# A change to a kernel

A Trainium2 kernel in raw Bass. Each change is traced through the code before it is run; then its result is given, and at the end why.

## The inputs

From the reference program:

~~~python
D_MODEL = 1024
BATCH = 1
SEQ = 1024
DEPTH = 2
DEC_BATCH = 8
DEC_SEQ = 4
PAST_LEN = 1024
PAGE_SIZE = 128
N_MIXERS = 2
N_META = 16
EPS = 1e-6
NEG_INF = -1e30
N_HEADS = 16
HEAD_DIM = D_MODEL // N_HEADS
N_KV_HEADS = 4
GROUP = N_HEADS // N_KV_HEADS
ATT_WIDTH = N_HEADS * HEAD_DIM
KV_WIDTH = N_KV_HEADS * HEAD_DIM
WINDOW = 128
ATT_BLOCK = 128
N_BUCKETS = 32
MAX_DISTANCE = 128
M_PROJ_FACTOR = 2
M_INNER = M_PROJ_FACTOR * D_MODEL
M_HEADS = 4
M_HEAD_DIM = M_INNER // M_HEADS
CONV_WIDTH = 4
MLSTM_CHUNK = 64
kernel_name = 'hybrid_swa_mlstm_meta_decode_step'
~~~

The reference program's inputs, by name, type and shape:

~~~text
x_prompt: float32 [1, 1024, 1024]
x_sample: float32 [8, 4, 1024]
cache_swa_k: float32 [1, 8, 128, 4, 64]
cache_swa_v: float32 [1, 8, 128, 4, 64]
cache_swa_meta_k: float32 [1, 8, 16, 4, 64]
cache_swa_meta_v: float32 [1, 8, 16, 4, 64]
state_mlstm_c: float32 [1, 8, 4, 512, 512]
state_mlstm_n: float32 [1, 8, 4, 512]
state_mlstm_m: float32 [1, 8, 4]
state_mlstm_conv: float32 [1, 8, 3, 2048]
meta_tokens: float32 [16, 1024]
rel_bias: float32 [32, 16]
norm_w: float32 [2, 1024]
swa_w_in: float32 [1, 1024, 2560]
swa_q_norm: float32 [1, 64]
swa_k_norm: float32 [1, 64]
swa_sinks: float32 [1, 16]
swa_w_out: float32 [1, 1024, 1024]
mlstm_w_in: float32 [1, 1024, 6144]
mlstm_conv_w: float32 [1, 4, 2048]
mlstm_conv_b: float32 [1, 2048]
mlstm_wq: float32 [1, 4, 512, 512]
mlstm_wk: float32 [1, 4, 512, 512]
mlstm_wv: float32 [1, 4, 512, 512]
mlstm_w_gates: float32 [1, 6144, 8]
mlstm_b_gates: float32 [1, 8]
mlstm_head_norm: float32 [1, 2048]
mlstm_skip: float32 [1, 2048]
mlstm_w_out: float32 [1, 2048, 1024]
~~~

## The kernel

This version passes the check below. Parts that the changes do not touch are left out, as marked.

~~~python
import numpy as np
import concourse.bass as bass
from concourse import mybir
F32 = mybir.dt.float32
F32R = mybir.dt.float32r
ALU = mybir.AluOpType
ACT = mybir.ActivationFunctionType
AX = mybir.AxisListType
D = 1024
SEQ = 1024
DECB = 8
DECT = 4
META = 16
NH = 16
HD = 64
KVH = 4
WIN = 128
NBK = 32
INNER = 2048
MH = 4
MD = 512
CW = 4
EPS = 1e-6
NEG = -1e30
P = 128
# ... lines 26 to 32 stand in the diff
RBAND = 384
RMETA = 144
RROW = RBAND + RMETA + META
KEYS = META + 2 * WIN
# ... lines 37 to 42 stand in the diff
    @property
    def v(self):
        return self.a + self.g * self.U if self.U else self.a
    def __add__(self, k):
        return Idx(self.a + k, self.g, self.U)
    def div(self, k):
        assert self.U % k == 0
        return self.a // k + self.g * (self.U // k) if self.U else self.a // k
    def mod(self, k):
        assert self.U % k == 0
        return self.a % k
def sweep(eng, start, n, U, step, peel=1, tail=0):
    turns = n // U
    end = turns - tail
    for j in range(peel * U):
        step(Idx(start + j))
    if end - peel > 1:
        with eng.Fori(peel, end) as g:
            for u in range(U):
                step(Idx(start + u, g, U))
    else:
        end = peel
    for j in range(end * U, n):
        step(Idx(start + j))
def due(n):
    n = n.v if isinstance(n, Idx) else n
    return max(n, 0) if isinstance(n, int) else n
def wait_apart(eng, sem, n):
    n = n.v if isinstance(n, Idx) else n
    if not isinstance(n, int):
        n = eng.to_reg(n)
        eng.wait_ge(sem, 1)
    eng.wait_ge(sem, due(n))
def diagonal_onehot():
    def bucket(d):
        d = np.maximum(d, 0)
        nf = np.maximum(d, 1).astype(np.float32)
        large = 16 + (np.log(nf / np.float32(16)) / np.float32(np.log(8.0)) * 16).astype(np.int32)
# ... lines 81 to 91 left out
def build(nc, a, o):
    sems = {}
    sem_suffix = ['']
    def sem(name):
        if name not in sems:
            sems[name] = nc.alloc_semaphore(name + sem_suffix[0])
        return sems[name]
    BASE = 1152
    def sb(name, shape, off, dt=F32):
        assert BASE + off + 4 * int(np.prod(shape[1:])) <= 229368, name
        return nc.alloc_sbuf_tensor_at("sb_" + name, shape, dt, offset=BASE + off)
    def scratch(name, shape):
        return nc.dram_tensor("scratch_" + name, shape, F32, kind="Internal").ap()
    def dram(ap, offset, pattern):
        return bass.AP(tensor=ap.tensor, offset=offset, ap=pattern)
    cur = [0]
    def const(name, shape):
        n = 4 * int(np.prod(shape[1:]))
        t = sb(name, shape, cur[0])
        cur[0] += -(-n // 32) * 32
        return t
    ident = const("ident", [P, P])
    ones = const("ones", [P, P])
    headsum = const("headsum", [P, P])
    epsc = const("epsc", [P, 1])
    vrow = const("vrow", [P, P])
    vcol = const("vcol", [P, P])
    nrow = const("nrow", [2, P])
    qkw = const("qkw", [P, 2])
    normw = vcol[:, 0:16].rearrange("p (l k) -> p l k", l=2)
    hvec = const("hvec", [P, 7, 4])
    convw_h = hvec[:, 0:4, :]
    convb_h, hnorm_h, skip_h = hvec[:, 4, :], hvec[:, 5, :], hvec[:, 6, :]
    relb = const("relb", [NBK + 1, NH])
    onehot_at = cur[0]
    onehot = const("onehot", [NBK + 1, RROW])
    rtab = const("rtab", [NH, RROW])
    sinkc = const("sinkc", [NH, 1])
    sinkv = const("sinkv", [P, 1])
    headsel = const("headsel", [NH, P])
    wg = const("wg", [P, 12, 2 * MH])
    brow = const("brow", [P, 1])
    WB = 8704
    assert cur[0] <= WB
    NSLOT = 3
    SLOT = KT * P * 4
    wraw = [sb(f"wraw{i}", [P, KT * P], WB + i * SLOT) for i in range(NSLOT)]
    whi = [sb(f"whi{i}", [P, KT * P], WB + (NSLOT + i) * SLOT, F32R) for i in range(NSLOT)]
    wlo = [sb(f"wlo{i}", [P, KT * P], WB + (2 * NSLOT + i) * SLOT, F32R) for i in range(NSLOT)]
# ... lines 141 to 147 stand in the diff
    xT = tiles("xT", KT, 16)
    M0 = BIG + 28 * TB
    xtok = [sb(f"xtok{i}", [P, D], M0 + i * 4 * D) for i in range(3)]
    sq = [tiles(f"sq{i}", 1, 36 + i) for i in range(2)]
    rb = [tiles(f"rb{i}", 1, 38 + i) for i in range(2)]
    xsq = [tiles(f"xsq{k}", 1, 33 + k if k < 7 else 28) for k in range(KT)]
    RB = 223872
    rbn = sb("rbn", [P, TP], RB)
    at = [BIG]
    def abuf(name, shape):
        t = sb(name, shape, at[0])
        at[0] += -(-4 * int(np.prod(shape[1:])) // 32) * 32
        assert at[0] <= BIG + 16 * TB
        return t
    bias = abuf("bias", [P, NH, KEYS])
    V0 = BIG + 26 * TB
    prob = [abuf(f"prob{i}", [P, 4, KEYS]) for i in range(3)] + [sb("prob3", [P, 4, KEYS], V0)]
    probm = [abuf(f"probm{i}", [P, 64]) for i in range(2)]
    probT = [abuf(f"probT{i}", [P, 8 * P]) for i in range(2)]
    probTm = [abuf(f"probTm{i}", [64, P]) for i in range(2)]
    og = [sb(f"og{i}", [P, 2, P], V0 + 4352 + 2048 + 1024 * i) for i in range(2)]
    ksw = abuf("ksw", [P, 2, NPR])
    vtok = abuf("vtok", [P, NBLK + 2, 256])
    vbd = abuf("vbd", [64, KVH, 256])
    S0 = [BIG + 36 * TB]
    def sbuf2(name, shape):
        t = sb(name, shape, S0[0])
        S0[0] += -(-4 * int(np.prod(shape[1:])) // 32) * 32
        return t
    ktok = sbuf2("ktok", [P, 3, 256])
    sinkb = sbuf2("sinkb", [P, NH])
    nsink = sbuf2("nsink", [P, NH])
    sinks = sbuf2("sinks", [P, 2])
    stat = sbuf2("stat", [P, 4, 6, 4])
    kc = [sbuf2(f"kc{i}", [P, 256]) for i in range(2)]
    vc = [sbuf2(f"vc{i}", [P, 256]) for i in range(2)]
    kmt = [sbuf2(f"kmt{i}", [META, 256]) for i in range(2)]
# ... lines 185 to 189 left out
    probS = [sb(f"probS{i}", [P, SKEYS], BIG + 15 * TB + 608 * i) for i in range(2)]
    pts = [sb(f"pts{i}", [P, 3, P], BIG + 15 * TB + 1216 + 1536 * i) for i in range(2)]
# ... lines 192 to 194 left out
    probM = sb("probM", [META, NH, META], BIG + 17408)
    assert S0[0] <= RB
    probMT = sb("probMT", [META, NH, META], BIG + 17408 + 4352)
# ... lines 198 to 200 left out
    acc, acc1 = tiles("acc", 1, 26), tiles("acc1", 1, 27)
    PARTS = [slice(0, 2 * GRP), slice(2 * GRP, TP)]
# ... lines 203 to 206 left out
    st = [tiles(f"st{i}", 1, 34 + i) for i in range(3)]
    xc = [tiles(f"xc{i}", 1, 37 + i) for i in range(2)]
    X0 = BIG + 39 * TB
    XPR = CW - 1 + NPR
    xr = [sb(f"xr{i}", [P, XPR + DECB * (CW - 1 + DECT) + 1], X0 + 4416 * i) for i in range(2)]
    assert X0 + 2 * 4416 <= RB
    cstate = sb("cstate", [P, 16, DECB * (CW - 1)], onehot_at)
    ctail = sb("ctail", [P, 16, 27], onehot_at + 1536)
    crow = sb("crow", [DECB * (CW - 1), INNER], BIG + 31 * TB)
    orow = sb("orow", [27, INNER], BIG + 8 * TB)
    x1T = tiles("x1T", KT, 0)
    uh, ul = tiles("uh", 4, 8, F32R), tiles("ul", 4, 12, F32R)
    R0 = [BIG + 16 * TB]
    def rbuf(name, shape, dt=F32):
        t = sb(name, shape, R0[0], dt)
# ... lines 222 to 247 left out
    abc = rbuf("abc", [P, NPR])
    ROWS = R0[0]
    rown = [sb(f"row{i}", [(MH, MH, MH, MH, MH, 2 * MH, P)[i], ICOL], ROWS + 4352 * i) for i in range(7)]
    gi, lf, cb, mm_, msk, fi, rs = rown
    fx = fi[0:MH, :]
# ... lines 253 to 260 left out
    ybuf = [sb(f"ybuf{i}", [P, NBLK, P], R0[0] + 4096 * i) for i in range(2)]
# ... lines 262 to 273 left out
    qz = sb("qz", [P, DECB * (4 * NSM + DECT)], onehot_at)
# ... lines 275 to 279 left out
    ytok = [sb(f"ytok{i}", [P, D], ROWS + 4096 * i) for i in range(2)]
    ps = [nc.alloc_psum_tensor(f"ps{i}", [P, 3, 512], F32) for i in range(2)]
    pm = [nc.alloc_psum_tensor(f"pm{i}", [P, 512], F32) for i in range(2)]
    xT_d = scratch("xT", [KT, P, TP])
    x1T_d = scratch("x1T", [KT, P, TP])
    krow_d = scratch("krow", [MH, ICOL])
    vnew_d = scratch("vnew", [DECB, DECT, 256])
    q_d, k_d, v_d = (scratch(n, [MH * 4, P, TP]) for n in "qkv")
    ga_d, gb_d = scratch("ga", [MH * 4, P, TP]), scratch("gb", [MH * 4, P, TP])
# ... lines 289 to 307 left out
    def product(pe, n, mt, k, c, ah, al, mid=None, made=None, groups=(0, 1, 2), ends=True):
# ... lines 309 to 313 left out
        for kk in range(k):
            if made is not None:
                pe.wait_ge(sem("rms_lo"), made + kk + 1)
            for i, (w, x) in enumerate(((H, ah), (H, al), (L, ah))):
                for g in groups:
                    last = pe.matmul(ps[s][:, g, 0:GRP], w[:, kk, c * P:(c + 1) * P],
                                     x[:, kk, g * GRP:(g + 1) * GRP],
# ... lines 321 to 334 left out
    def norm_sum(pe, total, l, g):
# ... lines 336 to 339 left out
        pe.matmul(pm[g % 2][:, 0:GRP], ones[:, :], total[:, 0, g * GRP:(g + 1) * GRP], start=True, stop=True)\
            .then_inc(sem("norm_mm"), 1)
    def norm_root(act, l):
        act.preload_act_table_set(LOG_EXP)
        for g in range(3):
            act.wait_ge(sem("norm_mm"), 3 * l + g + 1)
            act.activation(rbn[:, g * GRP:(g + 1) * GRP], pm[g % 2][:, 0:GRP], ACT.Ln, bias=epsc[:, 0:1], scale=1.0 / D)\
# ... lines 347 to 349 left out
    def scaled(dve, dst, s, g0, g1):
        return dve.tensor_tensor(dst, ps[s][:, g0:g1, 0:GRP],
                                 rbn[:, g0 * GRP:g1 * GRP].rearrange("p (g c) -> p g c", c=GRP), ALU.mult)
# ... lines 353 to 358 left out
    def hn_pe(pe, m, g):
# ... lines 360 to 362 left out
        pe.wait_ge(sem("hn_ln"), due(seq - 1))
        pe.matmul(pm[(3 * m.mod(2) + g) % 2][:, 0:GRP], headsum[:, :],
                  sq[m.mod(2)][:, 0, g * GRP:(g + 1) * GRP], start=True, stop=True)\
            .then_inc(sem("hn_grp"), 1)
    def hn_act(act, m):
# ... lines 368 to 370 left out
        for g in range(3):
            act.wait_ge(sem("hn_grp"), due(3 * m.v + g + 1))
            act.activation(r[:, 0, g * GRP:(g + 1) * GRP], pm[(3 * m.mod(2) + g) % 2][:, 0:GRP], ACT.Ln,
                           bias=epsc[:, 0:1], scale=1.0 / HD).then_inc(sem("hn_ln"), 1)
        act.wait_ge(sem("hn_ln"), due(3 * m.v + 3))
# ... lines 376 to 384 left out
    def keys_of(kv, f):
        return kqv[:, 0:2, 0:NPR] if kv % 2 == f else ksw[:, :, :]
    def att_scores(pe, s):
        kv, blk = s.mod(4), s.div(4)
        first = isinstance(blk, int) and blk == 0
        pe.wait_ge(sem("s_read"), due(s))
        for g in range(4):
# ... lines 392 to 395 left out
            if first:
# ... lines 397 to 402 left out
    def att_softmax_dve(dve, s):
# ... lines 404 to 407 left out
        for j in range(2):
            last = dve.scalar_tensor_tensor(prob[q][:, 2 * j:2 * j + 2, :], ps[j][:, 0:2, 0:KEYS], HD ** -0.5,
                                            bias[:, 4 * kv + 2 * j:4 * kv + 2 * j + 2, :], ALU.mult, ALU.add)
# ... lines 411 to 419 left out
        dve.tensor_tensor(stat[:, q, 3, :], stat[:, q, 1, :], sinkb[:, H], ALU.add).then_inc(sem("a_done"), 1)
# ... lines 421 to 427 left out
    def att_den(dve, s):
        q = s.mod(4)
        dve.wait_ge(sem("e_done"), due(s + 1))
        dve.tensor_tensor(stat[:, q, 4, :], stat[:, q, 2, :], stat[:, q, 3, :], ALU.add).then_inc(sem("den"), 1)
# ... lines 432 to 532 left out
    def meta_dve(dve):
        dve.wait_ge(sem("m_scores"), 1)
        for f in range(2):
            mm = dve.scalar_tensor_tensor(
# ... lines 537 to 539 left out
                ALU.mult, ALU.add)
# ... lines 541 to 551 left out
        dve.tensor_reduce(mstat[:, 32:48], probM[:, :, :], AX.X, ALU.add).then_inc(sem("m_v"), 1)
        dve.wait_ge(sem("m_v"), 6)
        dve.tensor_tensor(mstat[:, 32:48], mstat[:, 32:48], mstat[:, 16:32], ALU.add).then_inc(sem("m_v"), 1)
# ... lines 555 to 585 left out
    def samp_queries_dve(dve, b):
        q = b.mod(2)
        dve.wait_ge(sem("sa_scores"), due(b + (-1)))
        c = bass.ds(NPR + b.v * DECT, DECT)
# ... lines 590 to 624 left out
    def samp_softmax_dve(dve, b):
        q = b.mod(2)
        st = sstat[:, q, :]
        dve.wait_ge(sem("sa_scores"), due(b + 1))
        dve.wait_ge(sem("sa_pt"), due(b + (-1)))
        dve.scalar_tensor_tensor(probS[q][:, :], pm[q][:, 256:256 + SKEYS], HD ** -0.5, biasS[:, :], ALU.mult, ALU.add)\
            .then_inc(sem("sa_biased"), 1)
        dve.wait_ge(sem("sa_biased"), due(b + 1))
        dve.tensor_reduce(st[:, 0:1], probS[q][:, :], AX.X, ALU.max).then_inc(sem("sa_max"), 1)
        dve.wait_ge(sem("sa_max"), due(b + 1))
        dve.scalar_tensor_tensor(st[:, 1:2], st[:, 0:1], -1.0, sinks[:, 1:2], ALU.mult, ALU.min).then_inc(sem("sa_nmax"), 1)
    def samp_exp(act, b):
        q = b.mod(2)
        st = sstat[:, q, :]
        act.wait_ge(sem("sa_nmax"), due(b + 1))
        act.activation(probS[q][:, :], probS[q][:, :], ACT.Exp, bias=st[:, 1:2], accum_out=st[:, 2:3])
        act.activation(st[:, 3:4], sinks[:, 0:1], ACT.Exp, bias=st[:, 1:2]).then_inc(sem("sa_exp"), 1)
# ... lines 642 to 666 left out
    def samp_out_dve(dve, b):
        q = b.mod(2)
        st = sstat[:, q, :]
        dve.wait_ge(sem("sa_exp"), due(b + 1))
        dve.tensor_tensor(st[:, 4:5], st[:, 2:3], st[:, 3:4], ALU.add).then_inc(sem("sa_den"), 1)
        dve.wait_ge(sem("sa_den"), due(b + 1))
        dve.reciprocal(st[:, 5:6], st[:, 4:5]).then_inc(sem("sa_rden"), 1)
# ... lines 674 to 676 left out
        dve.tensor_scalar(obS[q][:, :], pm[q][:, 0:HD], st[:, 5:6], None, ALU.mult).then_inc(sem("sa_out"), 1)
# ... lines 678 to 681 left out
    def samp_gate(dve, b):
        q = b.mod(2)
        dve.wait_ge(sem("sa_ot"), due(b + 1))
        for f in range(2):
            r = slice(64 * f, 64 * f + 64)
            for kv in range(KVH):
                src = pm[q][0:HD, P + 32 * kv:P + 32 * kv + 16].rearrange("d (a f t) -> d a f t", f=2, t=DECT)[:, :, f, :]
                last = dve.tensor_tensor(ogS[r, 2 * kv:2 * kv + 2, bass.ds(b.v * DECT, DECT)], src,
                                         gate[r, 2 * kv:2 * kv + 2, bass.ds(NPR + b.v * DECT, DECT)], ALU.mult)
# ... lines 691 to 727 left out
    def x1_evict(dve, j, part, split=True):
        n, c = NS0 + KT * part + j, PARTS[part]
        x = xres[j % 2][:, 0, c]
        src = ps[j % 2][:, 2 * part:2 * part + 2 - part, 0:GRP]
        dve.wait_ge(sem("ps_full"), n + 1)
        dve.wait_ge(sem(f"xres{j % 2}"), 64 * part + 16 * (j // 2) + 16)
        xv = x.rearrange("p (g c) -> p g c", c=GRP)
        dve.tensor_tensor(xv, src, xv, ALU.add).then_inc(sem("x1_done"), 1)
# ... lines 736 to 745 left out
    def x1_square(gp, j, part):
# ... lines 747 to 749 left out
        if j == 0:
            gp.tensor_tensor(acc[:, 0, c], x, x, ALU.mult).then_inc(sem("x1_sq"), 1)
# ... lines 752 to 756 left out
        gp.tensor_tensor(acc[:, 0, c], acc[:, 0, c], acc1[:, 0, c], ALU.add).then_inc(sem("x1_add"), 1)
# ... lines 758 to 778 left out
    TURNS = [(10, 0, META)] + [(10, META + P * i, P) for i in range(NBLK)] + [(10, NPR, NSM)] \
        + [(0, 0, META), (0, META + P * (NBLK - 1), P), (0, NPR, NSM)]
# ... lines 781 to 828 left out
    def p1_sp(sp, h):
        for j in range(HS):
# ... lines 831 to 834 left out
            if j == 6:
                sp.wait_ge(sem("gate_mm"), 12 * h)
                sp.wait_ge(sem("gate_zero"), 1)
                for i, part in enumerate((2, 0, 1)):
                    for f in range(2):
                        rows = a["mlstm_w_gates"][0, bass.ds(part * INNER + MD * h, MD), 4 * f:4 * f + 4]
                        sp.dma_start(wg[:, 4 * i:4 * i + 4, 4 - 4 * f:8 - 4 * f],
                                     rows.rearrange("(k p) c -> p k c", p=P)).then_inc(sem("wg_in"), 16)
    def p1_store(eng, h, t, which):
        if which == 0:
            eng.wait_ge(sem("ga_done"), 4 * h + t + 1)
            eng.dma_start(ga_d[bass.ds(4 * h + t, 1)].rearrange("a p c -> p (a c)"), st[1][:, 0, :]).then_inc(sem("st1_out"), 16)
        else:
            eng.wait_ge(sem("gb_done"), 4 * h + t + 1)
            eng.dma_start(gb_d[bass.ds(4 * h + t, 1)].rearrange("a p c -> p (a c)"), st[2][:, 0, :]).then_inc(sem("st2_out"), 16)
    def p1_gp(gp, h):
        for t in range(4):
# ... lines 852 to 859 left out
            gp.tensor_copy(dst[:, 0:CW - 1], x[:, NPR:XPR])
            gp.tensor_copy(dst[:, CW - 1:27].rearrange("p (b w) -> p b w", b=DECB),
                           smp(x)[:, :, DECT:DECT + CW - 1]).then_inc(sem("tail_saved"), 1)
            gp.wait_ge(sem("xm_hi"), 4 * h + t + 1)
            gp.tensor_tensor(xml[:, t, 0:NPR], x[:, CW - 1:XPR], xmh[:, t, 0:NPR].bitcast(F32), ALU.subtract)
            gp.tensor_tensor(xml[:, t, NPR:T].rearrange("p (b t) -> p b t", b=DECB), smp(x)[:, :, CW - 1:],
                             xmh[:, t, NPR:T].bitcast(F32).rearrange("p (b t) -> p b t", b=DECB), ALU.subtract)\
                .then_inc(sem("xm_lo"), 1)
    def smp(x):
        return x[:, XPR:XPR + DECB * (CW - 1 + DECT)].rearrange("p (b t) -> p b t", b=DECB)
    def p1_pe(pe, h):
        for j in range(HS):
            n = slot1(h, j)
            if j < 12:
                if isinstance(h, int) and h == 0 and j == 0:
                    product(pe, n, tile1(h, j), KT, 0, h1h, h1l, made=2 * KT, mid=lambda kk: norm_mid(pe, 1, acc, kk))
                    gate_init(pe)
                else:
                    product(pe, n, tile1(h, j), KT, 0, h1h, h1l)
                continue
            ah, al = (xmh, xml) if j < 14 else (xch, xcl)
            if j == 14:
                pe.wait_ge(sem("xc_lo"), 4 * h + 4)
            if j == 12:
                pe.wait_ge(sem("xm_lo"), 4 * h + 4)
                pe.wait_ge(sem("wg_in"), 96 * h + 96)
            for c in range(2):
                i = 2 * (j - 12) + c
                product(pe, n, tile1(h, 12 + i), 4, c, ah, al)
                if i > 0:
                    gate_mm(pe, h, i - 1)
        gate_mm(pe, h, 11)
    def norm_mid(pe, l, total, kk):
        if kk == 5:
            norm_sum(pe, total, l, 0)
            norm_sum(pe, total, l, 1)
        if kk == 7:
            norm_sum(pe, total, l, 2)
# ... lines 898 to 911 stand in the diff
        def convolved(t):
            act.wait_ge(sem("conv_done"), 4 * h + t + 1)
            act.activation(xc[t % 2][:, 0, :], xc[t % 2][:, 0, :], ACT.Silu).then_inc(sem("xc_done"), 1)
            act.wait_ge(sem("xc_done"), 4 * h + t + 1)
            act.activation(xch[:, t, :], xc[t % 2][:, 0, :], ACT.Copy).then_inc(sem("xc_hi"), 1)
        for j in range(HS):
            t, s = j // 3, j % 2
            K4 = 4 * h + t + 1
            if j < 12:
                split_hi(act, slot1(h, j + 3), tile1(h, tile_of(j)) + 1)
                if j % 3 == 0:
                    if t > 0:
                        p1_store(act, h, t - 1, 0)
                        p1_store(act, h, t - 1, 1)
                    x = xr[t % 2]
                    act.wait_ge(sem("xm_in"), K4)
                    act.activation(xmh[:, t, 0:NPR], x[:, CW - 1:XPR], ACT.Copy)
                    act.activation(xmh[:, t, NPR:T].rearrange("p (b t) -> p b t", b=DECB), smp(x)[:, :, CW - 1:], ACT.Copy)\
                        .then_inc(sem("xm_hi"), 1)
                    convolved(t)
                elif j % 3 == 1:
                    z = sz[t % 2][:, 0, :]
                    act.wait_ge(sem("z_in"), K4)
                    act.activation(z, z, ACT.Silu).then_inc(sem("sz_done"), 1)
                else:
                    act.wait_ge(sem("o_in"), K4)
                    act.activation(st[0][:, 0, :], st[0][:, 0, :], ACT.Sigmoid).then_inc(sem("sg_done"), 1)
                continue
            if j == 12:
                p1_store(act, h, 3, 0)
            for c in range(2):
                i = 2 * (j - 12) + c
                m, b = tile1(h, 12 + i), i % 3
                act.wait_ge(sem("ps_full"), due(m + 1))
                if i < 3:
                    if i == 0:
                        act.wait_ge(sem("ga_done"), 4 * h + 4)
                    else:
                        act.wait_ge(sem(f"st{b}_out"), 128 * h + 64)
                else:
                    act.wait_ge(sem("gate_mm"), due(12 * h + i - 2))
                    act.wait_ge(sem(f"st{b}_out"), due((64 if b == 0 else 128) * h + (0 if b == 0 else 64) + 16 * (i // 3)))
                act.activation(v3(st[b][:, 0, :]), ps[c][:, :, 0:GRP], ACT.Copy,
# ... lines 955 to 957 left out
                act.dma_start((v_d, q_d, k_d)[i // 4][bass.ds(4 * h + i % 4, 1)].rearrange("a p c -> p (a c)"),
                              st[b][:, 0, :]).then_inc(sem(f"st{b}_out"), 16)
# ... lines 960 to 963 left out
    def p1_dve(dve, h):
# ... lines 965 to 967 left out
        for j in range(HS):
# ... lines 969 to 971 left out
            if j < 12:
                x, y = xr[t % 2], xc[t % 2]
                dve.wait_ge(sem("ps_full"), due(tile1(h, j) + 1))
                if j % 3 == 0:
                    dve.wait_ge(sem("xm_lo"), due(4 * h + t - 1))
                    scaled(dve, x[:, CW - 1:CW - 1 + 2 * GRP].rearrange("p (g c) -> p g c", g=2), s, 0, 2)
                    dve.tensor_tensor(x[:, CW - 1 + 2 * GRP:XPR], ps[s][:, 2, 0:NPR - 2 * GRP], rbn[:, 2 * GRP:NPR], ALU.mult)
                    dve.tensor_tensor(smp(x)[:, :, CW - 1:],
                                      ps[s][:, 2, NPR - 2 * GRP:T - 2 * GRP].rearrange("p (b t) -> p b t", b=DECB),
                                      rbn[:, NPR:T].rearrange("p (b t) -> p b t", b=DECB), ALU.mult).then_inc(sem("xm_in"), 1)
# ... lines 982 to 987 left out
                else:
# ... lines 989 to 991 left out
                    scaled(dve, v3(st[0][:, 0, :]), s, 0, 3).then_inc(sem("o_in"), 1)
# ... lines 993 to 998 left out
            if j % 3 == 0:
                dve.wait_ge(sem("ctx"), K4)
                xs, ys = smp(x), y[:, 0, NPR:T].rearrange("p (b t) -> p b t", b=DECB)
                for w in range(CW):
                    cw = convw_h[:, w, t:t + 1]
                    if w == 0:
                        dve.tensor_scalar(y[:, 0, 0:NPR], x[:, w:w + NPR], cw, convb_h[:, t:t + 1], ALU.mult, ALU.add)
                        last = dve.tensor_scalar(ys, xs[:, :, w:w + DECT], cw, convb_h[:, t:t + 1], ALU.mult, ALU.add)
                    else:
                        dve.wait_ge(sem("conv_step"), due(4 * c + w if isinstance(c, int) else 16 * h + 4 * t + w))
                        dve.scalar_tensor_tensor(y[:, 0, 0:NPR], x[:, w:w + NPR], cw, y[:, 0, 0:NPR], ALU.mult, ALU.add)
                        last = dve.scalar_tensor_tensor(ys, xs[:, :, w:w + DECT], cw, ys, ALU.mult, ALU.add)
# ... lines 1011 to 1014 left out
            if j % 3 == 1:
# ... lines 1016 to 1021 left out
                dve.scalar_tensor_tensor(st[2][:, 0, :], y[:, 0, :], skip_h[:, t:t + 1], sz[t % 2][:, 0, :],
                                         ALU.mult, ALU.mult).then_inc(sem("gb_done"), 1)
            if j % 3 == 2:
                dve.wait_ge(sem("sg_done"), K4)
                dve.wait_ge(sem("st1_out"), 128 * h + 16 * t)
                dve.scalar_tensor_tensor(st[1][:, 0, :], st[0][:, 0, :], hnorm_h[:, t:t + 1], sz[t % 2][:, 0, :],
                                         ALU.mult, ALU.mult).then_inc(sem("ga_done"), 1)
    S1 = 1 + NPR
# ... lines 1030 to 1032 left out
    def stok(x):
        return x[:, S1:ICOL].rearrange("r (b t) -> r b t", b=DECB)[:, :, 1:BS]
    def blocks(x):
        return x[:, 1 + META:1 + NPR].rearrange("r (b t) -> r b t", b=NBLK)
    def bc(x, shape):
        return x.rearrange("r (b a) -> r b a", a=1).to_broadcast(shape)
    def gates_sp(sp):
        sp.wait_ge(sem("row_zero"), 1)
        sp.dma_start(sfirst(fi[MH:2 * MH, :]), dram(a["state_mlstm_m"], 0, [[1, MH], [MH, DECB], [1, 1]]),
# ... lines 1042 to 1048 left out
        sp.dma_start(gi[:, :], fi[MH:2 * MH, :]).then_inc(sem("i_moved"), 16)
# ... lines 1050 to 1056 left out
        sp.dma_start(asam_d.rearrange("r (b t) -> r b t", b=DECB), stok(fx)).then_inc(sem("rows_out"), 16)
        sp.dma_start(arow_d, fx[:, :]).then_inc(sem("arow_out"), 16)
        sp.wait_ge(sem("decay"), 1)
        sp.dma_start(srow_d[0], scal[:, 0, :]).then_inc(sem("rows_out"), 16)
        sp.dma_start(srow_d[1], scal[:, 4, :]).then_inc(sem("rows_out"), 16)
        sp.wait_ge(sem("w_samp"), 1)
        sp.dma_start(wrow_d, wrow[:, :]).then_inc(sem("rows_out"), 16)
        sp.dma_start(o["prompt_mlstm_m"][0, 0].rearrange("(h a) -> h a", a=1), mm_[:, NPR:NPR + 1]).then_inc(sem("m_out"), 16)
        sp.dma_start(dram(o["sample_mlstm_m"], 0, [[1, MH], [MH, DECB], [1, 1]]),
                     scal[:, 1, NBLK + 1:].rearrange("h (b a) -> h b a", a=1),
                     allow_slow_non_contiguous=True).then_inc(sem("m_out"), 16)
        sp.wait_ge(sem("rs_done"), 1)
        sp.dma_start(krow_d, rs[32:32 + MH, :]).then_inc(sem("krow_out"), 16)
        sp.wait_ge(sem("rows_out"), 64)
        sp.dma_start(bcs[:, :, :, :].rearrange("p a h c -> p (a h c)"), dram(srow_d, 0, [[0, P], [1, 2 * MH * 17]]))\
            .then_inc(sem("rows_in"), 16)
        sp.dma_start(wsb[:, :, :].rearrange("p h n -> p (h n)"), dram(wrow_d, 0, [[0, P], [1, MH * NSM]])).then_inc(sem("rows_in"), 16)
        sp.dma_start(absm[:, :, :].rearrange("p h n -> p (h n)"), dram(asam_d, 0, [[0, SR], [1, MH * NSM]])).then_inc(sem("rows_in"), 16)
        sp.wait_ge(sem("arow_out"), 16)
        sp.dma_start(abc[:, :], dram(arow_d, 1, [[0, P], [1, NPR]])).then_inc(sem("abc_in"), 16)
        sp.wait_ge(sem("krow_out"), 16)
        for c in range(2):
            chunk_weights(sp, 0, c)
        sp.wait_ge(sem("m_out"), 32)
        sp.wait_ge(sem("col_done"), 1)
    def gates_gp(gp):
        steps = [(fi[:, :], 0.0), (msk[:, :], 1.0), (msk[:, 0:2], 0.0), (blocks(msk)[:, :, 0], 0.0),
                 (sfirst(msk), 0.0), (sfirst(msk, 1), 0.0), (rs[:, :], 0.0), (col[:, :, :], 0.0), (qz[:, :], 0.0)]
        for n, (t, v) in enumerate(steps):
            gp.wait_ge(sem("row_zero"), due(n))
            gp.memset(t, v).then_inc(sem("row_zero"), 1)
        gp.wait_ge(sem("row_zero"), len(steps))
        gp.wait_ge(sem("orow_out"), 32)
        for n, t in enumerate((uh, ul)):
            gp.wait_ge(sem("u_zero"), due(n))
            gp.memset(t[:, :, T:TP].bitcast(F32), 0.0).then_inc(sem("u_zero"), 1)
        gp.wait_ge(sem("u_zero"), 2)
    def gates_dve(dve):
        dve.wait_ge(sem("row_zero"), 1)
        step = [0]
        def done(ins):
# ... lines 1098 to 1110 stand in the diff
        done(dve.scalar_tensor_tensor(lf[:, :], fx[:, :], 0.0, cb[:, :], ALU.min, ALU.subtract))
        dve.wait_ge(sem("row_zero"), 8)
        done(dve.tensor_tensor_scan(cb[:, :], msk[:, :], lf[:, :], 0.0, ALU.mult, ALU.add))
        done(dve.memset(lf[:, 0:1], NEG))
        done(dve.memset(sfirst(lf), NEG))
        dve.wait_ge(sem("i_moved"), 16)
        done(dve.tensor_tensor_scan(mm_[:, :], lf[:, :], gi[:, :], 0.0, ALU.add, ALU.max))
        dve.tensor_tensor(fx[:, :], cb[:, :], mm_[:, :], ALU.subtract).then_inc(sem("a_row"), 1)
        done(dve.tensor_tensor(rs[0:MH, :], gi[:, :], cb[:, :], ALU.subtract))
        last = slice(META, META + P * NBLK + 1, P)
        done(dve.tensor_copy(scal[:, 0, 0:1], mm_[:, 0:1]))
        done(dve.tensor_copy(scal[:, 0, 1:NBLK + 1], mm_[:, META:META + P * (NBLK - 1) + 1:P]))
        done(dve.tensor_copy(scal[:, 0, NBLK + 1:], sfirst(mm_)))
        done(dve.tensor_copy(scal[:, 1, 0:NBLK + 1], mm_[:, last]))
        done(dve.tensor_copy(scal[:, 1, NBLK + 1:], sfirst(mm_, DECT)))
        done(dve.tensor_copy(scal[:, 2, 0:NBLK + 1], cb[:, last]))
        done(dve.tensor_copy(scal[:, 2, NBLK + 1:], sfirst(cb, DECT)))
        done(dve.tensor_tensor(scal[:, 3, :], scal[:, 2, :], scal[:, 1, :], ALU.subtract))
        dve.tensor_tensor(scal[:, 4, :], scal[:, 3, :], scal[:, 0, :], ALU.add).then_inc(sem("decay_arg"), 1)
        done(dve.tensor_scalar(gi[:, 0:1 + META], rs[0:MH, 0:1 + META], scal[:, 3, 0:1], None, ALU.add))
        done(dve.tensor_tensor(blocks(gi), blocks(rs[0:MH]), bc(scal[:, 3, 1:NBLK + 1], [MH, NBLK, P]), ALU.add))
        done(dve.tensor_tensor(stok(gi), stok(rs[0:MH]), bc(scal[:, 3, NBLK + 1:], [MH, DECB, DECT]), ALU.add))
        dve.wait_ge(sem("a_row"), 1)
        done(dve.tensor_tensor(wrow[:, :].rearrange("r (b t) -> r b t", b=DECB), stok(fx),
                               bc(scal[:, 0, NBLK + 1:], [MH, DECB, DECT]), ALU.add))
        dve.sem_inc(sem("exp_args"), 1)
        dve.wait_ge(sem("rs_done"), 2)
        for i in range(3):
            last = dve.tensor_copy(rss[:, NSM * i:NSM * i + NSM].rearrange("r (b t) -> r b t", b=DECB), stok(rs))
        last.then_inc(sem("rss"), 1)
        dve.wait_ge(sem("cell_in"), 16 * 4)
        dve.wait_ge(sem("col_t"), 1)
        done(dve.tensor_copy(col[0:META, 0, :], ps[0][0:META, 0, 0:P]))
        done(dve.tensor_copy(col[:, 1:4, :].rearrange("p c x -> p (c x)"), ps[0][:, 0, P:4 * P]))
        done(dve.tensor_copy(col[:, 4:8, :].rearrange("p c x -> p (c x)"), ps[0][:, 1, :]))
        done(dve.tensor_copy(col[:, 8, :], ps[0][:, 2, 0:P]))
        done(dve.tensor_copy(col[0:SR, 9, :], ps[0][0:SR, 2, P:2 * P]))
        done(dve.tensor_copy(sn[:, :, :].rearrange("p k c -> p (k c)"), ps[1][:, 0, 0:P]))
# ... lines 1149 to 1173 left out
    COL0 = [0] + [META + P * i for i in range(NBLK)] + [NPR]
# ... lines 1175 to 1209 left out
    def samp_load(sp, h):
        wait_apart(sp, sem("ul_done"), NCH * h)
        for i, src in enumerate((q_d, ga_d, gb_d)):
            sp.dma_start(smin[:, i, :, :], src[bass.ds(4 * h, 4), :, NPR:T].rearrange("k p t -> p k t")).then_inc(sem("smin"), 16)
        for i, src in enumerate((k_d, v_d)):
            for r in range(3):
                sp.dma_start(kv3[:, i, :, NSM * r:NSM * r + NSM], src[bass.ds(4 * h, 4), :, NPR:T].rearrange("k p t -> p k t"))\
                    .then_inc(sem("smin"), 16)
    def chunk_load(sp, h, c):
        n = ROWN[c]
        first = isinstance(h, int) and h == 0
        if not first or c > 1:
# ... lines 1222 to 1230 left out
    def chunk_gates(sp, h, c):
        n = ROWN[c]
        first = isinstance(h, int) and h == 0
        if not first or c > 1:
# ... lines 1235 to 1243 left out
    def cell_sp(sp, h):
# ... lines 1245 to 1254 left out
        first = isinstance(h, int) and h == 0
        if not first:
            samp_load(sp, h)
        for c in range(2):
            if not first:
                chunk_load(sp, h, c)
                chunk_weights(sp, h, c)
            if c == 0 and not first:
                sp.wait_ge(sem("w_done"), NCH * h)
                sp.dma_start(abc[:, :], dram(arow_d, ICOL * h + 1, [[0, P], [1, NPR]])).then_inc(sem("abc_in"), 16)
            if not first:
# ... lines 1266 to 1270 left out
        if first:
# ... lines 1272 to 1288 left out
    def cell_gp(gp, h, entry=False):
        def exponents(c):
            n = ROWN[c]
            if c == NCH - 1:
                gp.wait_ge(sem("head_set"), 4 * h + 4)
                gp.tensor_tensor(ees[:, :], habs[:, :], trism[:, :], ALU.add).then_inc(sem("e_ready"), 1)
# ... lines 1295 to 1301 left out
            gp.tensor_tensor(ee[c % 2][0:n, 0:n], abc[0:n, COL0[c]:COL0[c] + n], tri[0:n, 0:n], ALU.add)\
# ... lines 1303 to 1332 left out
        def gated(c):
# ... lines 1334 to 1337 left out
            gp.tensor_tensor(u[:, :, 0:n], u[:, :, 0:n], gb[:, :, 0:n], ALU.add).then_inc(sem("u_add"), 1)
# ... lines 1339 to 1382 left out
    def cell_pe(pe, h, entry=False):
# ... lines 1384 to 1504 left out
        def out_part(i, groups, rows=range(4)):
# ... lines 1506 to 1508 left out
            for k in rows:
                for t, (w, x) in enumerate(((H, uh), (H, ul), (L, uh))):
                    for g in groups:
                        last = pe.matmul(ps[i % 2][:, g, 0:GRP], w[:, k, c * P:(c + 1) * P],
                                         x[:, k, g * GRP:(g + 1) * GRP], start=(k == 0 and t == 0), stop=(k == 3 and t == 2))
# ... lines 1514 to 1627 left out
    def cell_dve(dve, h, entry=False):
        step = [0]
        def done(ins):
            ins.then_inc(sem("cell_step"), 1)
            step[0] += 1
            wait_apart(dve, sem("cell_step"), CELL_STEPS * h + step[0])
# ... lines 1634 to 1647 left out
        def sample_state(b, k):
            u = u_samp(b, k)
            dve.wait_ge(sem("u_ready"), due(NU * h + u + 1))
            dve.scalar_tensor_tensor(scs[b % 2][:, k, :], scs[b % 2][:, k, :], hbc[:, 1, NP + b:NP + b + 1], U_[u % 2],
                                     ALU.mult, ALU.add).then_inc(sem("c_done"), 1)
# ... lines 1653 to 1666 left out
        def key_state(c):
# ... lines 1668 to 1670 left out
            else:
                ins = dve.scalar_tensor_tensor(nst[:, :], nst[:, :], hbc[:, 1, c:c + 1], nsum[c % 2][:, :], ALU.mult, ALU.add)
# ... lines 1673 to 1677 left out
        def denominator(c):
            n, r = ROWN[c], c % 2
            x = cs[0:n, r, :]
            done(dve.scalar_tensor_tensor(x[:, 1:2], x[:, 0:1], -1.0, x[:, 0:1], ALU.mult, ALU.max))
            done(dve.tensor_tensor(x[:, 1:2], x[:, 1:2], hcol[0:n, c, 2:3], ALU.max))
            dve.reciprocal(x[:, 1:2], x[:, 1:2])
        def statistics(c):
            n, r = ROWN[c], c % 2
            x = cs[0:n, r, :]
            done(dve.bn_stats(x[:, 2:8], numerator(c)))
            done(dve.bn_aggr(x[:, 8:10], x[:, 2:8]))
            dve.tensor_scalar(x[:, 10:11], x[:, 9:10], x[:, 1:2], x[:, 1:2], ALU.mult, ALU.mult).then_inc(sem("var"), 1)
        def prompt_state(c, k):
# ... lines 1691 to 1695 left out
            else:
                ins = dve.scalar_tensor_tensor(cst[:, k, :], cst[:, k, :], hbc[:, 1, c:c + 1], U, ALU.mult, ALU.add)
            ins.then_inc(sem("c_done"), 1)
        def normed(c):
# ... lines 1700 to 1702 left out
            done(dve.tensor_tensor(x[:, 11:12], x[:, 10:11], x[:, 1:2], ALU.mult))
# ... lines 1704 to 1738 left out
        def enter_sums():
            small(0)
            done(dve.tensor_tensor(ntmp[:, :, :].rearrange("p k (b a) -> p k b a", a=1), snh,
                                   hbc[:, 1, NP:].rearrange("p (k b a) -> p k b a", k=1, a=1).to_broadcast([P, 4, DECB, 1]), ALU.mult))
            dve.tensor_copy(cs[0:NSM, 1, 12:13], SM0[0:NSM, 64:65])
            done(dve.tensor_tensor(snwh, ntmp[:, :, :].rearrange("p k (b a) -> p k b a", a=1),
                                   SM0[:, 0:4 * DECB].rearrange("p (k b a) -> p k b a", k=4, a=1), ALU.add))
# ... lines 1746 to 1756 left out
        for c in range(NP):
# ... lines 1758 to 1776 left out
            done(dve.tensor_copy(cs[0:n, r, 0:1], SM[0:n, 0:1]))
# ... lines 1778 to 1793 left out
        done(dve.tensor_copy(cs[0:NSM, 1, 0:1], cs[0:NSM, 1, 12:13]))
# ... lines 1795 to 1807 left out
        for i in range(KT):
            dve.wait_ge(sem("o_full"), KT * h + i + 1)
            dve.tensor_tensor(v3(x1T[:, i, :]), ps[i % 2][:, :, 0:GRP], v3(x1T[:, i, :]), ALU.add).then_inc(sem("o_done"), 1)
# ... lines 1811 to 1816 left out
    def final_pe(pe):
# ... lines 1818 to 1822 left out
        for j in range(KT):
            last = pe.transpose(ps[1][0:NSM, j // 4, (j % 4) * P:(j % 4) * P + P], x1T[:, j, NPR:T], ident[:, :])
# ... lines 1825 to 1847 left out
            sp.dma_start(o["y_prompt"][0].rearrange("(i p) d -> p i d", p=P)[:, :, P * j:P * j + P], ybuf[j % 2][:, :, :])\
                .then_inc(sem(f"y_out{j % 2}"), 16)
        sp.wait_ge(sem("ys_ev"), 1)
        sp.dma_start(o["y_sample"].rearrange("b t d -> (b t) d"), ytok[0][0:NSM, :]).then_inc(sem("out"), 16)
        sp.wait_ge(sem("out"), 48)
        sp.wait_ge(sem("y_out0"), 16 * 4)
        sp.wait_ge(sem("y_out1"), 16 * 4)
        sp.wait_ge(sem("cst_out"), 16 * MH)
        sp.wait_ge(sem("sc_out0"), 64 * MH)
        sp.wait_ge(sem("sc_out1"), 64 * MH)
        sp.wait_ge(sem("orow_out"), 32)
    w_out0 = a["swa_w_out"][0].rearrange("(k p) n -> p k n", p=P)
    with nc.Block() as block:
        @block.sync
        def _(sp):
            for dst, src in ((ident, "c_ident"), (headsum, "c_headsum"), (onehot, "c_onehot"), (headsel, "c_headsel")):
                sp.dma_start(dst[:, :], a[src]).then_inc(sem("consts"), 16)
            sp.dma_start(crow[:, :], a["state_mlstm_conv"][0].rearrange("b w c -> (b w) c")).then_inc(sem("consts"), 16)
            for n in range(NTT):
                sp.wait_ge(sem("xt_t"), due(n - 2))
                for src, r0, nr in input_parts(n):
                    sp.dma_start(xtok[n % 3][r0:r0 + nr, :], src).then_inc(sem(f"xtok{n % 3}"), 16)
            for n in range(3):
                slot_load(sp, Idx(n), w_in0[:, :, in_order[n]:in_order[n] + P], KT)
            sp.wait_ge(sem("xt_ev"), NTT)
            for k in range(KT):
                sp.dma_start(xT_d[k], xT[:, k, :]).then_inc(sem(f"xT_saved{k}"), 16)
            for n in range(3, NS0):
                slot_load(sp, Idx(n), w_in0[:, :, in_order[n]:in_order[n] + P], KT)
            for n in range(NS0, NS0 + 3):
                slot_load(sp, Idx(n), w_out0[:, :, (n - NS0) * P:(n - NS0 + 1) * P], KT)
            sp.wait_ge(sem("ps_full"), NS0)
            sp.wait_ge(sem("hn_done"), 2)
            sp.dma_start(ksw[0:64, :, :], kqv[64:128, 0:2, 0:NPR]).then_inc(sem("ks_in"), 16)
            sp.dma_start(ksw[64:128, :, :], kqv[0:64, 0:2, 0:NPR]).then_inc(sem("ks_in"), 16)
            sp.wait_ge(sem("rel_saved"), 16)
            def bias_load(kv, cols, off, row):
                sp.dma_start(bias[:, 4 * kv:4 * kv + 4, cols],
# ... lines 1886 to 1892 stand in the diff
            for kv in range(KVH):
                bias_load(kv, slice(2 * P, KEYS), RBAND + P - 1, RROW)
                bias_load(kv, slice(P, 2 * P), 2 * P - 1, RROW)
            sp.wait_ge(sem("tk_copied0"), 1)
            sp.wait_ge(sem("g_attn"), 3)
            for g in range(4):
                sp.dma_start(vbd[META * g:META * g + META, :, 64 * g:64 * g + 64],
                             vtok[0:META, 0, :].rearrange("k (h d) -> k h d", h=KVH)).then_inc(sem("vbd_in"), 16)
            for kv in range(KVH):
                sp.wait_ge(sem("biased"), 2 * kv + 2)
                bias_load(kv, slice(2 * P, KEYS), RBAND + RMETA, 0)
                bias_load(kv, slice(0, P), P - 1, RROW)
            sp.wait_ge(sem("g_attn"), 8)
            for H in range(NH):
                r = 32 * (H // 4) + DECT * (H % 4)
                sp.dma_start(biasS[r:r + DECT, 0:META], dram(rel_d, H * HREL + RBAND + RMETA, [[0, DECT], [1, META]]))\
                    .then_inc(sem("sa_bias"), 16)
                sp.dma_start(biasS[r:r + DECT, META:SKEYS], dram(rel_d, H * HREL + P - 1, [[RROW, DECT], [1, SKEYS - META]]))\
                    .then_inc(sem("sa_bias"), 16)
            turned_all(sp)
            sp.dma_start(vnew_d.rearrange("b t c -> (b t) c"), vtok[0:NSM, NBLK + 1, :]).then_inc(sem("vnew"), 16)
            sp.dma_start(knew_d.rearrange("b t c -> (b t) c"), ktok[0:NSM, 2, :]).then_inc(sem("knew"), 16)
            sp.wait_ge(sem("vnew"), 16)
            sp.wait_ge(sem("knew"), 16)
            for name, tok, last, src in (("k", ktok, 1, knew_d), ("v", vtok, NBLK, vnew_d)):
                sp.dma_start(o[f"prompt_swa_{name}"][0, 0].rearrange("t h d -> t (h d)"), tok[:, last, :])\
                    .then_inc(sem("l0_out"), 16)
                sp.dma_start(o[f"prompt_swa_meta_{name}"][0, 0].rearrange("t h d -> t (h d)"), tok[0:META, 0, :])\
                    .then_inc(sem("l0_out"), 16)
                cache = o[f"sample_swa_{name}"][0].rearrange("b t h d -> b t (h d)")
                old = a[f"cache_swa_{name}"][0].rearrange("b t h d -> b t (h d)")
                sp.dma_start(cache[:, WIN - DECT:WIN, :], src).then_inc(sem("l0_out"), 16)
                sp.dma_start(cache[:, 0:WIN - DECT, :], old[:, DECT:WIN, :]).then_inc(sem("l0_out"), 16)
            for b in range(2):
                samp_loads(sp, Idx(b))
            for j in range(KT):
                x1_load(sp, j, 0)
                if j + 2 < DECB:
                    samp_loads(sp, Idx(j + 2))
            sp.wait_ge(sem("sa_lo"), 1)
            for j in range(KT):
                x1_load(sp, j, 1)
            x1_spill(sp, 2 * KT - 1)
            heads(sp, p1_sp)
# ... lines 1937 to 1943 stand in the diff
            gp.memset(epsc[:, :], EPS).then_inc(sem("g_const"), 1)
            gp.memset(xT[:, :, T:TP], 0.0).then_inc(sem("g_const"), 1)
            gp.wait_ge(sem("g_const"), 3)
            gp.memset(relb[NBK:NBK + 1, :], NEG).then_inc(sem("g_const"), 1)
            gp.wait_ge(sem("xt_ev"), NTT)
            for k in range(4, KT):
                gp.tensor_tensor(xsq[k][:, 0, :], xT[:, k, :], xT[:, k, :], ALU.mult).then_inc(sem("sq_pool"), 1)
            for n, (i, j) in enumerate(((4, 5), (6, 7), (4, 6))):
                gp.wait_ge(sem("sq_pool"), 4 + n)
                gp.tensor_tensor(xsq[i][:, 0, :], xsq[i][:, 0, :], xsq[j][:, 0, :], ALU.add).then_inc(sem("sq_pool"), 1)
            gp.wait_ge(sem("ps_full"), NS0)
            gp.memset(bias[:, :, 0:P], NEG).then_inc(sem("g_attn"), 1)
            gp.memset(vtok[:, 0, :], 0.0).then_inc(sem("g_attn"), 1)
            gp.memset(vbd[:, :, :], 0.0).then_inc(sem("g_attn"), 1)
            gp.wait_ge(sem("g_const"), 4)
            gp.wait_ge(sem("g_attn"), 3)
            gp.wait_ge(sem("hn_done"), 10)
            for t in (qsb[0], qsb[1]):
                gp.memset(t[:, :, :], 0.0).then_inc(sem("g_attn"), 1)
            gp.wait_ge(sem("g_attn"), 5)
            gp.memset(biasS[:, :], 0.0).then_inc(sem("g_attn"), 1)
            gp.wait_ge(sem("gate_in"), KT)
            gp.memset(oh[:, :, T:TP].bitcast(F32), 0.0).then_inc(sem("g_attn"), 1)
            gp.memset(ol[:, :, T:TP].bitcast(F32), 0.0).then_inc(sem("g_attn"), 1)
            def att_step(s):
                if not (isinstance(s.v, int) and s.v + 1 >= UNITS):
                    att_scale(gp, s + 1)
                if not (isinstance(s.v, int) and s.v == 0):
                    att_low(gp, s + (-1))
            att_scale(gp, Idx(0))
            sweep(gp, 0, UNITS, 8, att_step, peel=1, tail=1)
            att_low(gp, Idx(UNITS - 1))
            gp.memset(wg[:, :, :], 0.0).then_inc(sem("g_conv"), 1)
            for part in range(2):
                for j in range(KT):
                    x1_square(gp, j, part)
            gp.wait_ge(sem("x1_add"), 2 * KT)
            gp.sem_inc(sem("sq_sum"), 1)
# ... lines 1982 to 1987 left out
            for x in (xmh, xml):
                gp.memset(x[:, :, T:TP].bitcast(F32), 0.0).then_inc(sem("g_conv"), 1)
            gp.wait_ge(sem("norm_mm"), 6)
            for i in range(2):
                gp.memset(xc[i][:, 0, T:TP], 0.0).then_inc(sem("g_conv"), 1)
# ... lines 1993 to 2028 left out
            pe.wait_ge(sem("hn_ln"), 30)
# ... lines 2030 to 2075 left out
        def _(act):
# ... lines 2077 to 2137 left out
            for x in range(SLOTS):
# ... lines 2139 to 2141 left out
                if x == 47:
                    act.wait_ge(sem("sa_gated"), DECB)
                    act.activation(oh[:, :, NPR:T], ogS[:, :, :], ACT.Copy).then_inc(sem("sa_hi"), 1)
# ... lines 2145 to 2152 left out
        def _(dve):
# ... lines 2154 to 2172 left out
            for n, (i, j) in enumerate(((0, 1), (2, 3), (0, 2), (0, 4))):
# ... lines 2174 to 2177 left out
                dve.tensor_tensor(xsq[i][:, 0, :], xsq[i][:, 0, :], xsq[j][:, 0, :], ALU.add).then_inc(sem("sq_step"), 1)
# ... lines 2179 to 2192 left out
            dve.wait_ge(sem("g_attn"), 3)
# ... lines 2194 to 2225 left out
            for x in range(SLOTS):
# ... lines 2227 to 2233 left out
                if x == 47:
                    dve.wait_ge(sem("sa_hi"), 1)
                    dve.tensor_tensor(ol[:, :, NPR:T], ogS[:, :, :], oh[:, :, NPR:T].bitcast(F32), ALU.subtract)\
# ... lines 2237 to 2320 left out
~~~

## The check

Each version is built for the chip and then run in the instruction-level simulator with its race detector on. The run must end, and the outputs must be finite and agree with the reference within bounds. A version can fail by a data race, a semaphore race, a deadlock, NaN or inf, wrong values, a read of memory that it has not written, or a refusal by the build. The simulator fills memory that was never written with NaN and refuses most reads of bytes that still belong to an earlier tile. The race detector takes semaphore waits and drains, with what follows from them, as order. Queue order serves between TensorE's matmuls and transposes, except in the row-tile case below; on another engine it does not order a compute instruction's write after an earlier compute instruction's read, whatever the distance. It also counts as data races, when nothing orders them, two engines on one PSUM bank and 32-partition quadrant, reads included; two matmuls from different row tiles of one tiling mode into one bank and quadrant; and two Pool instructions in which different Q7 cores both read or both write the same 16 partitions, the cores being counted from each operand's start partition. A wait on an engine's compute instruction covers its earlier compute instructions. Most reads of SBUF or PSUM bytes last written under another tensor's name are refused, padding included.

## Change 1, to the kernel above

~~~diff
--- before.py
+++ after.py
@@ -26,7 +26,7 @@
 NPR = META + SEQ
 NSM = DECB * DECT
 T = NPR + NSM
-GRP = 360
+GRP = 358
 TP = 3 * GRP
 KT = D // P
 NBLK = SEQ // WIN
@@ -37,6 +37,7 @@
 SKEYS = META + WIN + DECT
 ICOL = 1 + NPR + DECB * (DECT + 1)
 SR = 3 * NSM
+GSTR = T // 4
 class Idx:
     def __init__(self, a, g=0, U=0):
         self.a, self.g, self.U = a, g, U
@@ -141,7 +142,7 @@
     BIG = WB + 3 * NSLOT * SLOT
     TB = -(-4 * TP // 32) * 32
     def tiles(name, n, first, dt=F32):
-        return sb(name, [P, n, TP], BIG + first * TB, dt)
+        return sb(name, [P, n, TB // 4], BIG + first * TB, dt)[:, :, 0:TP]
     hh, hl = tiles("hh", KT, 0, F32R), tiles("hl", KT, KT, F32R)
     kqv = tiles("kqv", 12, 16)
     gate = tiles("gate", KT, 28)
@@ -898,14 +899,14 @@
     def gate_init(pe):
         pe.wait_ge(sem("g_conv"), 1)
         pe.wait_ge(sem("norm_ln"), 6)
-        for g in range(3):
-            last = pe.matmul(pm[0][32 * g:32 * g + 2 * MH, 0:GRP], wg[:, 0, :], acc[:, 0, 0:GRP], start=True, stop=False,
+        for g in range(4):
+            last = pe.matmul(pm[0][32 * g:32 * g + 2 * MH, 0:GSTR], wg[:, 0, :], acc[:, 0, 0:GSTR], start=True, stop=False,
                              skip_group_check=True)
         last.then_inc(sem("gate_zero"), 1)
     def gate_mm(pe, h, i):
         pe.wait_ge(sem("qkv_ev"), 12 * h + i + 1)
-        for g in range(3):
-            last = pe.matmul(pm[0][32 * g:32 * g + 2 * MH, 0:GRP], wg[:, i, :], st[i % 3][:, 0, g * GRP:(g + 1) * GRP],
+        for g in range(4):
+            last = pe.matmul(pm[0][32 * g:32 * g + 2 * MH, 0:GSTR], wg[:, i, :], st[i % 3][:, 0, g * GSTR:(g + 1) * GSTR],
                              start=False, stop=False, skip_group_check=True)
         last.then_inc(sem("gate_mm"), 1)
     def p1_act(act, h):
@@ -1098,13 +1099,13 @@
             ins.then_inc(sem("row_step"), 1)
             step[0] += 1
             dve.wait_ge(sem("row_step"), step[0])
-        n = NPR - 2 * GRP
-        for g in range(3):
+        n = NPR - 3 * GSTR
+        for g in range(4):
             r = 32 * g
-            w = n if g == 2 else GRP
-            dve.tensor_scalar(fi[:, 1 + g * GRP:1 + g * GRP + w], pm[0][r:r + 2 * MH, 0:w], brow[r:r + 2 * MH, 0:1], None, ALU.add)
-        done(dve.tensor_scalar(stok(fi), pm[0][64:64 + 2 * MH, n:n + NSM].rearrange("r (b t) -> r b t", b=DECB),
-                               brow[64:64 + 2 * MH, 0:1], None, ALU.add))
+            w = n if g == 3 else GSTR
+            dve.tensor_scalar(fi[:, 1 + g * GSTR:1 + g * GSTR + w], pm[0][r:r + 2 * MH, 0:w], brow[r:r + 2 * MH, 0:1], None, ALU.add)
+        done(dve.tensor_scalar(stok(fi), pm[0][96:96 + 2 * MH, n:n + NSM].rearrange("r (b t) -> r b t", b=DECB),
+                               brow[96:96 + 2 * MH, 0:1], None, ALU.add))
         dve.sem_inc(sem("i_rows"), 1)
         dve.scalar_tensor_tensor(cb[:, :], fx[:, :], -1.0, fx[:, :], ALU.mult, ALU.max).then_inc(sem("f_abs"), 1)
         dve.wait_ge(sem("f_ln"), 1)
@@ -1886,7 +1887,7 @@
                              dram(rel_d, 4 * kv * HREL + off, [[row, P], [HREL, 4], [1, cols.stop - cols.start]]))\
                     .then_inc(sem(f"bias_in{kv}"), 16)
             sp.dma_start(sinkb[:, :], dram(a["swa_sinks"], 0, [[0, P], [1, NH]])).then_inc(sem("sinkb_in"), 16)
-            for r in range(0, 96, 32):
+            for r in range(0, P, 32):
                 for f in range(2):
                     sp.dma_start(brow[r + MH - MH * f:r + 2 * MH - MH * f, :],
                                  dram(a["mlstm_b_gates"], MH * f, [[1, MH], [1, 1]])).then_inc(sem("brow_in"), 16)
@@ -1937,7 +1938,7 @@
             for t, c in (("st0_out", 64), ("st1_out", 128), ("st2_out", 128)):
                 sp.wait_ge(sem(t), due(c * MH))
             sp.wait_ge(sem("l0_out"), 16 * 8)
-            sp.wait_ge(sem("brow_in"), 96)
+            sp.wait_ge(sem("brow_in"), 128)
         @block.gpsimd
         def _(gp):
             gp.memset(ones[:, :], 1.0).then_inc(sem("g_const"), 1)
~~~

### Trace

1. Hunks in order.
- `GRP = 358`: `TP` becomes 1074. It touches every three-group product (`ps`, `pm`), `v3`, `PARTS`, `rbn` and the scratch shapes.
- `GSTR = T // 4`: a new constant.
- `tiles` allocates `TB // 4` columns and returns a slice 0:TP.
- `gate_init`, `gate_mm`: four column groups of GSTR into `pm[0]` at partitions 0, 32, 64 and 96, instead of three of GRP.
- `gates_dve`: reads four groups; the sample rows now come from partition 96. It touches `fi`, `brow` and `pm[0]`.
- `brow` loads: four replicas instead of three, on semaphore `brow_in`.
- The final `brow_in` wait goes from 96 to 128.

2. Numbers. NPR = 16 + 1024 = 1040, NSM = 8*4 = 32, T = 1072. TP was 1080 and is 3*358 = 1074, still at least T, leaving two padding columns, 1072 and 1073. GSTR = 268 and 4*268 = 1072 = T exactly, so no token is lost by the floor division.

3. Do tile addresses move? `TB = -(-4 * TP // 32) * 32`: 4*1074 = 4296, rounded up to 32 gives 4320; before, 4*1080 = 4320. TB is unchanged, so BIG + first*TB, V0, X0 and M0 stay. `TB // 4` = 1080, so each allocated row keeps its old size, and tile k of an n-tile buffer still starts at k*4320 bytes. Without this hunk a [P, n, 1074] buffer would pack at 4296, so aliases counted in TB would shift; the hunk keeps them. The space sum for `tiles` is identical, and `rbn` shrinks by 24 bytes at RB.

4. Is the returned slice usable where a tensor handle stood? Uses such as `hh[...]`, `kqv[:, 0:2, 0:NPR]` and `xT[:, k, :]` index the result again. The passing code already slices access patterns twice: `fx = fi[0:MH, :]` followed by `fx[:, :]`, and `hnorm_h[:, t:t+1]`. So this form is supported. A merge of the tile and column dims of a multi-tile buffer would no longer be contiguous (1074 of 1080). In the printed lines no such merge is on a buffer made by `tiles`; merges such as `"a p c -> p (a c)"` are on DRAM tensors, which are dense. Uses in left-out lines cannot be judged.

5. Are the padding columns written before full-width reads? `gp.memset(xT[:, :, T:TP], 0.0)` writes 1072:1074, as do the memsets of `oh`, `ol`, `xmh`, `xml`, `xc`, `uh` and `ul`, all spelled T:TP. Products then write 3*358 columns, and readers use `v3` or g*GRP, which end at 1074. Bytes 1074:1080 are never named by an access through the slice. `xT_d` and the rest are [.., P, TP], so the DMA sides agree: `xT_d[k]` and `xT[:, k, :]` are both [128, 1074].

6. The `xm` split in `p1_dve`. Groups 0 and 1: `x[:, 3:719]` takes 716 columns from `ps[s][:, 0:2, 0:358]`. Next, `x[:, CW - 1 + 2 * GRP:XPR]` is 719:1043, 324 columns, from `ps[s][:, 2, 0:324]`. The samples are `ps[s][:, 2, 324:356]`, 32 columns, below 358. Shapes agree. Each matmul output is 358 fp32 = 1432 bytes, inside one 2 KiB bank.

7. `PARTS` becomes 0:716 and 716:1074. Could part 0 now need attention columns not made yet? The boundary moves down from 720, and both lie in block 5 (656 to 784), so part 0 needs a subset of what it needed. Part 1 gains columns 716:720, made no later than the others of that block. In `x1_evict`, part 1's `src` is one group of 358, and the slice 716:1074 is 358 wide.

8. `gate_init`, g = 0..3: outputs `pm[0][0:8]`, `[32:40]`, `[64:72]`, `[96:104]`, columns 0:268. Is a start at 96 legal? The Trainium skill's TensorE page places column tiles at output partitions 0/32/64/96 and gives a measured 4x4 packing. Its remark that quadrant 3 is "not supported" belongs to the `xbus_sel` table for weight loading, not to tile positions. What the builder itself asserts about 96 is not printed; that doubt remains. The operands are plain fp32, K = 128 from partition 0, M = 8, so there is one row tile and four column tiles.

9. Do four `start=True` matmuls into one bank disturb each other? The PSUM page says a first matmul clears the bits of its bank over the quadrants that it writes. Each g owns its own quadrant, so the bits of g = 0 survive g = 3. After that, `gate_mm` uses `start=False` over the same 268 columns, whose bits were set by the init. Init reads `acc[:, 0, 0:268]`, a subset of the former 0:360, multiplied by zero weights after `g_conv` 1.

10. Is quadrant 3 of `pm[0]` free then? Its former user in phase 1 is `norm_sum`, which writes 128 partitions for g = 0 and 2, and the ScalarE Ln reads them. `gate_init` waits `norm_ln` 6, the last of l = 1. Quadrants 0 to 2 needed the same freedom throughout the heads, and a full-width user would already have struck those.

11. `gate_mm`, i = 0: `st[0][:, 0, g*268:(g+1)*268]`; g = 3 covers 804:1072, inside TP and written by the eviction that `qkv_ev` announces. Last i = 11: `st[2]`, same range. `gate_mm` is incremented by the last matmul, now g = 3; matmuls complete in program order, so it covers the earlier three. The count per call stays one, so waits such as `12 * h` hold.

12. `gates_dve`: n = 1040 - 804 = 236. g = 0: `fi[:, 1:269]` from partitions 0:8, w = 268. g = 1: 269:537. g = 3: `fi[:, 805:1041]`, w = 236, ending at 1 + NPR. Samples: `pm[0][96:104, 236:268]`, 32 columns as [8, 8, 4], matching `stok(fi)`. Token 804 + 236 = 1040 is the first sample, so values land correctly. The instruction has one PSUM tensor input plus a pointer scalar from `brow` at the same partition 96; 8 partitions from 96 are in range. The outputs are disjoint, and `done` waits on the last, which covers the earlier ones.

13. Who writes `brow[96:104]`? `for r in range(0, P, 32)` gives r = 96; f = 0 writes 100:104 and f = 1 writes 96:100. Eight DMAs of 16 make 128, and `sp.wait_ge(sem("brow_in"), 128)` ends the sync program of this block. `gates_dve` prints no `brow_in` wait of its own, so it rests on the end of the block, which previously waited for the then full 96. The place where `gates_dve` is called is left out. The count moved together with the loads.

14. Weighing: strides, token ranges, semaphore totals and quadrants all agree. The riskiest new access is the matmul output and DVE read at partition 96 of `pm[0]`; it is closed by `range(0, P, 32)` with the 128 wait and by column tile 96 being a listed position. The remaining doubts are a builder check on 96 or a left-out merge over a `tiles` buffer, both build refusals. The forecast is that the version passes.

Verdict before the run: it passes the check (chance of passing: 75 in 100).

### Result

The version passed the check. It also gave the right result on a Trainium2 chip.

## Why change 1 passed

A near version failed with a data race:

~~~text
RaceCondition: Single-core race (core 0)
WRITE(sb_ol_143) without proper synchronization with prior op READ(sb_kqv_77) which is PE instruction #1567, but this WRITE is only synchronized with PE instructions through #1566.
Prior Instruction I-3132 :  PE Matmult wait:S[hn_ln]>=30 out=[dt.float32@pm0_set:[[512, 16], [1, 128]]] in=[dt.float32@sb_ident_49_set:[[128, 128], [1, 128]], dt.float32@sb_kqv_77_set+10740:[[12888, 128], [1, 16]]] start_tensor_calc=True stop_tensor_calc=True is_transpose=True tile_size=(128, 32) tile_position=(0, 0) 
Current Instruction I-891 :  PL Memset out=[dt.float32@sb_ol_143_set+1072:[[8592, 128], [1074, 8], [1, 2]]] mode=Const constant=0  update:S[g_attn]++1
~~~

From that version to this one:

~~~diff
--- before.py
+++ after.py
@@ -143,5 +143,5 @@
     TB = -(-4 * TP // 32) * 32
     def tiles(name, n, first, dt=F32):
-        return sb(name, [P, n, TP], BIG + first * TB, dt)
+        return sb(name, [P, n, TB // 4], BIG + first * TB, dt)[:, :, 0:TP]
     hh, hl = tiles("hh", KT, 0, F32R), tiles("hl", KT, KT, F32R)
     kqv = tiles("kqv", 12, 16)
~~~

The easiest break is the aliasing by tile index. `tiles` places a buffer at `BIG + first * TB` with TB = 4320, while GRP = 358 makes a row 4296 bytes. The line that keeps it right is `[P, n, TB // 4]` sliced to `[:, :, 0:TP]`: 1080 columns, so tile k stays at k*4320.

The near version packs at TP. Its message shows it: `kqv` row 12888 = 12*1074, `ol` step 1074. The read starts at element 10740 = 10*1074, the first 16 columns of `kqv` tile 10, at BIG + 69120 + 42960 = BIG + 112080. The `ol` memset writes columns 1072:1074 of eight tiles. The line placing `ol` is left out; of whole tile indices, only index 18 overlaps the read. Its last padding then falls at 77760 + 30072 + 4288 = 112120, columns 10 and 11 of `kqv` tile 10. Nothing orders the Pool write after that PE read; the message says the write is synchronized only through #1566.

At stride 4320, that padding lies at 112288 and `kqv` tile 10 starts at 112320, so the same unordered pair is disjoint. The message and code decide this.

The trace in hindsight. Step 3 decided it: it gives 4320 against 4296 and says the aliases "would shift" without the hunk, which the near version's race bears out. Step 14 ranks partition 96 as the riskiest access instead, and step 5 checks the `ol` padding only for being written, not for whose bytes it shares. No step's conclusion is false; step 5 says bytes 1074:1080 where it means columns.

Step 4 rested on left-out merges, step 8 on an unprinted builder check, step 13 on an unprinted call of `gates_dve`, and step 10 partly on the passing code's freedom. The pass settles the builder's acceptance of partition 96 and of the sliced buffers; the chip run gave the right result as well.

To carry over. When a change shrinks a tile's row while buffers are aliased at a rounded per-tile stride, check that every multi-tile buffer still steps by that stride, and see whose bytes each padding write then reaches.
